# A change to a kernel

A Trainium2 kernel in raw Bass. Each change is traced through the code before it is run; then its result is given, and at the end why.

## The inputs

From the reference program:

~~~python
D_MODEL = 1024
BATCH = 1
SEQ = 256
DEPTH = 2
N_A_LAYERS = DEPTH // 2
N_B_LAYERS = DEPTH - N_A_LAYERS
N_DENSE = (DEPTH + 1) // 2
N_MOE = DEPTH // 2
DN_HEADS = 8
DN_DK = 128
DN_DV = 128
DN_CONV = 4
DN_CHUNK = 64
SW_Q_HEADS = 16
SW_KV_HEADS = 4
SW_HEAD_DIM = 64
SW_WINDOW = 128
SW_BLOCK = 128
D_FF = 2816
N_EXPERTS = 8
TOP_K = 2
D_EXPERT = 2816
DEEP_ALPHA = (2 * DEPTH) ** 0.25
DEEP_BETA = (8 * DEPTH) ** -0.25
LN_EPS = 1e-5
RMS_EPS = 1e-6
kernel_name = "yoco_deltanet_swa_sink_alibi_moe_deepnorm"
_drawn_inputs = setup_inputs
def setup_inputs(seed: int = 0) -> dict:
    key = jax.random.key(seed)
    ks = jax.random.split(key, 20)
    f32 = jnp.float32
    D = D_MODEL
    def nrm(k, shape, scale):
        return jax.random.normal(k, shape, f32) * scale
    dn_in_width = 2 * DN_HEADS * DN_DK + 2 * DN_HEADS * DN_DV + 2 * DN_HEADS
    dt = jnp.exp(jax.random.uniform(ks[3], (N_A_LAYERS, DN_HEADS), f32,
                                    math_log(1e-3), math_log(1e-1)))
    dt_bias = dt + jnp.log(-jnp.expm1(-dt))
    n_kv = SW_KV_HEADS * SW_HEAD_DIM
    w_k = nrm(ks[7], (D, n_kv), D ** -0.5)
    w_v = nrm(ks[8], (D, n_kv), D ** -0.5 * DEEP_BETA)
    return {
        "x": jax.random.normal(ks[0], (BATCH, SEQ, D), f32),
        "dn_w_in": nrm(ks[1], (N_A_LAYERS, D, dn_in_width), D ** -0.5),
        "dn_conv_w": nrm(ks[2], (N_A_LAYERS, DN_CONV, 2 * DN_HEADS * DN_DK + DN_HEADS * DN_DV), DN_CONV ** -0.5),
        "dn_a_log": jnp.log(jax.random.uniform(ks[4], (N_A_LAYERS, DN_HEADS), f32, 1.0, 16.0)),
        "dn_dt_bias": dt_bias,
        "dn_norm_w": 1.0 + nrm(ks[5], (N_A_LAYERS, DN_DV), 0.02),
        "dn_w_out": nrm(ks[6], (N_A_LAYERS, DN_HEADS * DN_DV, D), (DN_HEADS * DN_DV) ** -0.5 * DEEP_BETA),
        "w_kv_shared": jnp.concatenate([w_k, w_v], axis=1),
        "sw_w_q": nrm(ks[9], (N_B_LAYERS, D, SW_Q_HEADS * SW_HEAD_DIM), D ** -0.5),
        "sw_sinks": nrm(ks[10], (N_B_LAYERS, SW_Q_HEADS), 1.0),
        "sw_w_out": nrm(ks[11], (N_B_LAYERS, SW_Q_HEADS * SW_HEAD_DIM, D), (SW_Q_HEADS * SW_HEAD_DIM) ** -0.5 * DEEP_BETA),
        "ffn_w_gu": nrm(ks[12], (N_DENSE, D, 2 * D_FF), D ** -0.5),
        "ffn_w_down": nrm(ks[13], (N_DENSE, D_FF, D), D_FF ** -0.5 * DEEP_BETA),
        "moe_w_router": nrm(ks[14], (N_MOE, D, N_EXPERTS), D ** -0.5),
        "moe_w_gu": nrm(ks[15], (N_MOE, N_EXPERTS, D, 2 * D_EXPERT), D ** -0.5),
        "moe_w_down": nrm(ks[16], (N_MOE, N_EXPERTS, D_EXPERT, D), D_EXPERT ** -0.5 * DEEP_BETA),
        "ln_g": 1.0 + nrm(ks[17], (DEPTH, 2, D), 0.02),
        "ln_b": nrm(ks[18], (DEPTH, 2, D), 0.02),
    }
def setup_inputs(seed=0):
    import zlib
    import numpy as np
    out = dict(_drawn_inputs(seed))
    spreads = {}
    factors = {'dn_norm_w': 8.0, 'sw_sinks': 4.658}
    for name, (base, spread) in spreads.items():
        noise = np.random.default_rng([zlib.crc32(name.encode()), seed]).standard_normal(out[name].shape)
        drawn = base * np.exp(spread * noise) if base else spread * noise
        out[name] = __import__('jax').numpy.asarray(drawn.astype(out[name].dtype))
    for name, factor in factors.items():
        out[name] = (out[name] * factor).astype(out[name].dtype)
    return out
~~~

## The kernel

This version passes the check below. Parts that the changes do not touch are left out, as marked.

~~~python
from contextlib import ExitStack
import concourse.bass as bass
from concourse import mybir
ALU = mybir.AluOpType
ACT = mybir.ActivationFunctionType
AX = mybir.AxisListType
F32 = mybir.dt.float32
F32R = mybir.dt.float32r
U32 = mybir.dt.uint32
I32 = mybir.dt.int32
P = 128
BIG = 1.0e30
# ... lines 13 to 15 left out
AHEAD = 3
def trunk(nc, x_in, w_in, conv_w, a_log, dt_bias, norm_w, w_out, w_kv, w_q, sinks, w_o, w_gu, w_down,
          w_router, moe_gu, moe_down, ln_g, ln_b, out):
    _, T, D = x_in.shape
    NB = T // P
    KD = D // P
    H = a_log.shape[1]
    DK = P
    TAPS = conv_w.shape[1]
    QKV = conv_w.shape[2] // P
# ... lines 26 to 28 left out
    HD = w_kv.shape[1] // (2 * HKV)
    FF = w_down.shape[1]
    FC = FF // 256
    E = w_router.shape[2]
    ALPHA = float(4 ** 0.25)
# ... lines 34 to 40 left out
    U_Q = U_KV + 2
    U_O = U_Q + 4
    U_MOE = U_O + 4
    CHUNKS = FF // 512 + 1
    GU_E = 4 * (CHUNKS - 1) + 2
# ... lines 46 to 52 left out
    with ctx:
        def sb(name, shape, dt=F32, where=None):
            return (where or ctx).enter_context(nc.sbuf_tensor(name, shape, dt))
        def sem(name):
            return ctx.enter_context(nc.semaphore(name))
# ... lines 58 to 63 left out
        ident = sb("ident", [P, P])
        ones = sb("ones", [P, P])
        tri_incl = sb("tri_incl", [P, P])
# ... lines 67 to 71 left out
        ps = ctx.enter_context(nc.psum_tensor("ps", [P, 8, 512], F32))
# ... lines 73 to 113 left out
        with ExitStack() as a:
# ... lines 115 to 121 left out
            oT_lo = sb("oT_lo", [P, KD, T], F32R, where=a)
# ... lines 123 to 128 left out
        xg = sb("xg", [P, D])
        xg_hi = sb("xg_hi", [P, KD, P], F32R)
        xg_lo = sb("xg_lo", [P, KD, P], F32R)
        sgE = sb("sgE", [P, 2, 512])
        actE = sb("actE", [P, 2, 512])
        hE_hi = sb("hE_hi", [P, 2 * FC, P], F32R)
# ... lines 135 to 165 stand in the diff
        hi_ready, lo_ready, unit_used = sem("hi_ready"), sem("lo_ready"), sem("unit_used")
        x_here, small_here, bcast_here = sem("x_here"), sem("small_here"), sem("bcast_here")
        ln_here, sink_here = sem("ln_here"), sem("sink_here")
        consts = sem("consts")
        turned, turn_hi, turn_lo = sem("turned"), sem("turn_hi"), sem("turn_lo")
        ln_var, ln_rstd, ln_done = sem("ln_var"), sem("ln_rstd"), [sem(f"ln_done{b}") for b in range(NB)]
        conv_step, tap_ready, silu_done = sem("conv_step"), sem("tap_ready"), sem("silu_done")
        z_done, cw_turned, cw_here = sem("z_done"), sem("cw_turned"), sem("cw_here")
        ab_cut, ab_mm, ab_here = sem("ab_cut"), sem("ab_mm"), sem("ab_here")
        g_act, g_dve, g_pe = sem("g_act"), sem("g_dve"), sem("g_pe")
        block0_done, x_scaled = sem("block0_done"), sem("x_scaled")
        q_turned, q_squared, k_squared, ss_here, rk_here = (
            sem(n) for n in ("q_turned", "q_squared", "k_squared", "ss_here", "rk_here"))
        kv_turned, kv_taken = sem("kv_turned"), sem("kv_taken")
        gdiff, gmin, decay_here, dmul = sem("gdiff"), sem("gmin"), sem("decay_here"), sem("dmul")
        kback, kback_taken = sem("kback"), sem("kback_taken")
        kk_mm, kk_taken, kq_taken, kq_decayed = (sem(n) for n in ("kk_mm", "kk_taken", "kq_taken", "kq_decayed"))
        kscaled, qg_here = sem("kscaled"), sem("qg_here")
        inv_id, inv_p, inv_pc, inv_r, inv_rc = (sem(f"inv_{n}") for n in ("id", "p", "pc", "r", "rc"))
        scan_mm, scan_ev = sem("scan_mm"), sem("scan_ev")
        o_mm, o_sq, o_ms, o_rms, o_done = (sem(f"o_{n}") for n in ("mm", "sq", "ms", "rms", "done"))
        zn_done = sem("zn_done")
        ffn_silu, ffn_act, ffn_hi, ffn_lo = sem("ffn_silu"), sem("ffn_act"), sem("ffn_hi"), sem("ffn_lo")
        kB_act, kB_dve, vB_here, qB_here = sem("kB_act"), sem("kB_dve"), sem("vB_here"), sem("qB_here")
# ... lines 190 to 200 stand in the diff
        y_out, y_there, y_free = sem("y_out"), sem("y_there"), sem("y_free")
        picked_here = [sem(f"picked_here{b}") for b in range(NB)]
        out_done = sem("out_done")
        dve_chain, act_chain, pool_chain = sem("dve_chain"), sem("act_chain"), sem("pool_chain")
# ... lines 205 to 207 left out
        z_v = w_in[0][:, QKV * P:QKV * P + D].rearrange("(a k p) (c n) -> a c p k n", p=P, k=4, n=512)
        out_v = w_out[0].rearrange("(u k p) n -> u p k n", p=P, k=2)
        gu_v = columns(w_gu[0], 0, 2 * FF, 256)
        down_v = w_down[0].rearrange("(u k p) n -> u p k n", p=P, k=2)
        kv_v = columns(w_kv, 0, 2 * HKV * HD, 256)
# ... lines 213 to 221 stand in the diff
        def slot(buf, j):
            return buf[:, j % (RAW if buf is raw else CUT), :]
        def xT_part(buf, s):
            return buf[:, 4 * (s % 2):4 * (s % 2) + 4, (s // 2) * P:(s // 2) * P + P]
        @block.sync
        def _(sp_):
            def load(j, it, src, view, **dims):
# ... lines 229 to 274 left out
            sp_.wait_ge(route_here, 1)
# ... lines 276 to 278 left out
            for b in range(NB):
                sp_.wait_ge(ln_done[b], 4)
# ... lines 281 to 283 left out
        def _(pool):
            n = [0]
            def link(ins):
                n[0] += 1
                ins.then_inc(pool_chain, 1)
            def settle():
                pool.wait_ge(pool_chain, n[0])
            def select(t, op, fill, base, pattern, mult):
                settle()
                link(pool.affine_select(out=t, in_=t, compare_op=op, fill=fill, base=base,
                                        pattern=pattern, channel_multiplier=mult))
# ... lines 295 to 325 left out
            pool.sem_inc(consts, 1)
# ... lines 327 to 334 left out
            for gr in range(4):
                s = slice(4 * gr, 4 * gr + 4)
                pool.tensor_tensor(Nm[:, s, :], Nm[:, s, :],
                                   nbeta[:, gr // 2, 4 * (gr % 2):4 * (gr % 2) + 4].unsqueeze(2).to_broadcast([P, 4, P]),
                                   ALU.mult).then_inc(dmul, 1)
# ... lines 340 to 342 left out
            for c, s in ((0, egl), (1, eg)):
                pool.tensor_tensor(kt[:, c, :, :], kt[:, c, :, :],
                                   s[:, :].unsqueeze(2).to_broadcast([P, H, P]), ALU.mult).then_inc(kscaled, 1)
            for gr in range(4):
                s = slice(4 * gr, 4 * gr + 4)
                pool.wait_ge(kq_taken, gr + 1)
                pool.tensor_tensor(DT[:, s, :], DT[:, s, :], Tm[:, s, :], ALU.mult).then_inc(kq_decayed, 1)
            pool.wait_ge(g_act, 7)
            pool.wait_ge(kk_mm, 4)
            pool.tensor_tensor(conv[:, 0:H, P:T], conv[:, 0:H, P:T], eG[:, :, :], ALU.mult).then_inc(qg_here, 1)
            pool.wait_ge(z_done, 4)
            pool.wait_ge(bcast_here, 48)
            for b in range(NB):
                v = zn[:, b, :].rearrange("p (h d) -> p h d", h=H)
                pool.tensor_tensor(v, v, nw[:, :].unsqueeze(1).to_broadcast([P, H, P]), ALU.mult).then_inc(zn_done, 1)
# ... lines 358 to 360 left out
            def norm(i):
                for b in range(NB):
                    pool.wait_ge(ln_var, 2 * i + b + 1)
                    rsqrt(lnrs[:, b:b + 1], lnve[:, b:b + 1]).then_inc(ln_rstd, 1)
                if i < 3:
                    pool.wait_ge(ln_done[0], i + 1)
# ... lines 367 to 384 stand in the diff
            norm(1)
            link(pool.memset(kT2[64:128, :, 0, :], 0.0))
            link(pool.memset(kT2[0:64, :, 1, :], 0.0))
            settle()
            pool.dma_start(sk[:, :], sinks[0].partition_broadcast(P)).then_inc(sink_here, 16)
            for c, (base, op) in enumerate(((0, ALU.is_ge), (P, ALU.is_gt), (0, ALU.is_ge))):
                d = dist[:, c * P:(c + 1) * P]
                link(pool.iota(d, [[-1, P]], base=base, channel_multiplier=1, allow_small_or_imprecise_dtypes=True))
                if c == 1:
                    select(d, ALU.is_gt, BIG, 0, [[1, P]], -1)
                else:
                    select(d, ALU.is_ge, BIG, 0, [[-1, P]], 1)
# ... lines 397 to 414 stand in the diff
                for s in range(E * p + E - 1, E * p + E + 1):
                    pool.wait_ge(y_there, 16 * s)
                    pool.sem_inc(y_free, 1)
            pool.sem_inc(y_free, 1)
            gathers(0)
            pool.wait_ge(route_here, 1)
# ... lines 421 to 427 stand in the diff
                                            bass.IndirectOffsetOnAxis(ap=row[:, i, b, :], axis=0)
                                            ).then_inc(picked_here[b], 16)
            norm(3)
# ... lines 431 to 439 left out
        def _(act):
# ... lines 441 to 447 left out
            def copy(dst, src, scale=1.0):
                return act.activation(dst, src, ACT.Copy, scale=scale)
            def turn(i):
                for s in range(4):
                    act.wait_ge(turned, 4 * i + s + 1)
                    copy(xT_part(xT_hi, s), ps[:, 4 + s, :].rearrange("p (k t) -> p k t", k=4)).then_inc(turn_hi, 1)
            act.dma_start(wab[:, :, :], w_in[0][:, QKV * P + D:].rearrange("(k p) n -> p k n", p=P)).then_inc(wab_here, 16)
            act.dma_start(cw_rows[:, :], conv_w[0].rearrange("a (c p) -> (a c) p", p=P)).then_inc(small_here, 16)
            act.wait_ge(wab_here, 16)
            copy(wab_hi[:, :, :], wab[:, :, :]).then_inc(ab_cut, 1)
# ... lines 458 to 460 left out
            copy(cw[:, :], ps[:, 0, 0:TAPS * QKV]).then_inc(cw_here, 1)
# ... lines 462 to 464 left out
            def project(u):
                used(U_QKV + u)
                for m in range(2):
                    t = 2 * u + m
                    act.activation(conv[:, t, :], ps[:, t % 4, 0:T], ACT.Copy,
                                   scale=cw[:, (TAPS - 1) * QKV + t:(TAPS - 1) * QKV + t + 1]).then_inc(tap_ready, 1)
# ... lines 471 to 484 left out
            act.activation(sp[0][:, :, :], ab[:, :, 0:H], ACT.Exp, scale=-1.0).then_inc(g_act, 1)
# ... lines 486 to 541 left out
            def take(first, end):
                for i, (dst, bank) in list(enumerate(scan_moves()))[first:end]:
                    act.wait_ge(scan_mm, i + 1)
                    act.activation(dst, ps[:, bank, :].rearrange("p (h c) -> p h c", h=4), ACT.Copy,
                                   scale=-1.0 if i in (2, 3) else 1.0).then_inc(scan_ev, 1)
# ... lines 547 to 580 left out
            for m in range(2):
                copy(kT2[0:64, 2 * m, 0, :], ps[0:64, m, 0:T]).then_inc(kB_act, 1)
                copy(kT2[64:128, 2 * m, 1, :], ps[0:64, m, 0:T]).then_inc(kB_act, 1)
            cut_hi(U_KV + 1 + AHEAD)
            def queries(u):
                used(U_Q + u)
                for m in range(2):
                    copy(qT[:, 2 * u + m, :], ps[:, Q_BANK[u % 2], m * T:(m + 1) * T],
                         scale=float(HD) ** -0.5).then_inc(qB_here, 1)
            def exps(gi):
# ... lines 591 to 597 left out
                act.activation(ske[:, st, :, :], ske[:, st, :, :], ACT.Exp).then_inc(sc_exp, 1)
            def turn_probs(gi):
                for r in range(3):
                    n_ = 3 * gi + r
                    act.wait_ge(pt_mm, n_ + 1)
                    copy(pT[:, 4 * r:4 * r + 4, :], ps[:, 4 + n_ % 2, :].rearrange("p (h q) -> p h q", h=4)).then_inc(pt_taken, 1)
            def attended(gi):
                act.wait_ge(pv_mm, gi + 1)
                copy(oT_hi[:, 2 * gi:2 * gi + 2, :], ps[:, 6, :].rearrange("p (k t) -> p k t", k=2)).then_inc(pv_hi, 1)
# ... lines 607 to 622 left out
            exps(3)
            attended(2)
            cut_hi(U_O + 0 + AHEAD)
            turn_probs(3)
# ... lines 627 to 640 stand in the diff
                    for i in range(2):
                        act.wait_ge(xg_turned, 2 * s + i + 1)
                        copy(xg_hi[:, 4 * i:4 * i + 4, :], ps[:, 6 + i, :].rearrange("p (k s) -> p k s", k=4)).then_inc(xg_hi_here, 1)
                def round_h(s, c):
                    act.wait_ge(ff_turned, CHUNKS * s + c + 1)
                    n_ = 4 if c < CHUNKS - 1 else 2
                    copy(hE_hi[:, 4 * c:4 * c + n_, :], ps[:, 6 + c % 2, 0:n_ * P].rearrange("p (m s) -> p m s", m=n_)).then_inc(h_hi, 1)
                def turn_of(it, last):
                    for b in range(2):
                        s = E * p + b + 2 * it
                        for l in range(PER_E):
# ... lines 652 to 657 stand in the diff
                                    used(j, it)
                                    act.activation(sgE[:, c % 2, 0:256], ps[:, 2 * (c % 2), 0:256], ACT.Silu).then_inc(silu_here, 1)
                                elif c < CHUNKS - 1 and t == 0 and a == 1:
                                    used(j, it)
# ... lines 662 to 664 left out
                            elif l == GU_E:
                                round_h(s, CHUNKS - 2)
                            elif l == GU_E + 2:
                                round_h(s, CHUNKS - 1)
                            elif l == GU_E + 5:
                                if not (last and b == 1):
                                    round_xg(s + 1)
                            elif l == PER_E - 1:
                                act.wait_ge(y_free, s + 1)
                                used(j, it)
                                copy(ysb[:, :], ps[:, 4:6, :].rearrange("p b n -> p (b n)")).then_inc(y_out, 1)
                                act.wait_ge(y_out, s + 2)
                                act.dma_start(ys_v[p][b + 2 * it], ysb[:, :]).then_inc(y_there, 16)
                if p:
                    for l in range(AHEAD):
# ... lines 680 to 687 stand in the diff
            experts(0)
            act.wait_ge(route_here, 1)
            full = act.value_load(cint[0:1, 0:1], min_val=0, max_val=T)
            with act.If(full > P):
                experts(1)
        @block.vector
        def _(dve):
            n = [0]
            def link(ins):
                n[0] += 1
                ins.then_inc(dve_chain, 1)
            def settle():
                dve.wait_ge(dve_chain, n[0])
            def step(ins):
                link(ins)
                settle()
            def cut_lo(j, it=0):
                dve.wait_ge(hi_ready, j + 1 + PER_IT * it)
                dve.tensor_tensor(slot(lo, j), slot(raw, j), slot(hi, j).bitcast(F32), ALU.subtract).then_inc(lo_ready, 1)
            def used(j, it=0):
                dve.wait_ge(unit_used, j + 1 + PER_IT * it)
            def turn(i):
                for s in range(4):
                    dve.wait_ge(turn_hi, 4 * i + s + 1)
                    dve.tensor_tensor(xT_part(xT_lo, s), ps[:, 4 + s, :].rearrange("p (k t) -> p k t", k=4),
                                      xT_part(xT_hi, s).bitcast(F32), ALU.subtract).then_inc(turn_lo, 1)
            def norm(i, bank, last=None):
                for b in range(NB):
# ... lines 716 to 725 left out
                    settle()
                    step(dve.bn_aggr(bnmv[:, b, :], bnst[:, b, :, :].rearrange("p q s -> p (q s)")))
                    dve.tensor_scalar(lnve[:, b:b + 1], bnmv[:, b, 1:2], 1e-5, None, ALU.add).then_inc(ln_var, 1)
                    if b == 0:
                        dve.wait_ge(ln_here, 32 * (i + 1))
                    step(dve.scalar_tensor_tensor(out=x[:, b, :], in0=x[:, b, :], scalar=bnmv[:, b, 0:1], in1=lng[:, :],
                                                  op0=ALU.subtract, op1=ALU.mult))
                    dve.wait_ge(ln_rstd, 2 * i + b + 1)
                    dve.scalar_tensor_tensor(out=x[:, b, :], in0=x[:, b, :], scalar=lnrs[:, b:b + 1], in1=lnb[:, :],
                                             op0=ALU.mult, op1=ALU.add).then_inc(ln_done[b], 1)
            def over(v, width=P):
                return v.unsqueeze(2).to_broadcast([P, v.shape[1], width])
# ... lines 738 to 744 stand in the diff
            cut_lo(0)
            cut_lo(1)
            cut_lo(2)
            dve.wait_ge(cw_here, 1)
            def project(u):
                for d in range(1, TAPS):
                    for m in range(2):
# ... lines 752 to 757 left out
                        dve.scalar_tensor_tensor(out=conv[:, t, d:T], in0=ps[:, t % 4, 0:T - d], scalar=cw[:, w:w + 1],
                                                 in1=conv[:, t, d:T], op0=ALU.mult, op1=ALU.add).then_inc(conv_step, 1)
# ... lines 760 to 768 left out
            dve.scalar_tensor_tensor(out=sp[2][:, :, :], in0=sp[1][:, :, :], scalar=-1.0, in1=sp[1][:, :, :],
                                     op0=ALU.mult, op1=ALU.max).then_inc(g_dve, 1)
# ... lines 771 to 773 left out
            dve.tensor_scalar(sp[4][:, :, :], sp[3][:, :, :], 1.0, None, ALU.add).then_inc(g_dve, 1)
# ... lines 775 to 787 left out
            dve.scalar_tensor_tensor(out=g[:, :, :], in0=sp[1][:, :, :], scalar=-1.0,
                                     in1=ea[:, :].unsqueeze(1).to_broadcast([P, NB, H]),
                                     op0=ALU.mult, op1=ALU.mult).then_inc(g_dve, 1)
# ... lines 791 to 794 left out
            dve.tensor_tensor(sp[0][:, 0, :], ps[:, 6, 2 * H:3 * H], G[:, 0, :], ALU.subtract).then_inc(g_dve, 1)
            project(6)
            for gr in range(4):
                s = slice(4 * gr, 4 * gr + 4)
                dve.wait_ge(g_pe, 2 + gr)
                dve.tensor_tensor(Nm[:, s, :], ps[:, 4 + gr, :].rearrange("p (h c) -> p h c", h=4),
                                  over(G[:, gr // 2, 4 * (gr % 2):4 * (gr % 2) + 4]), ALU.subtract).then_inc(gdiff, 1)
# ... lines 802 to 818 left out
            for i in range(8):
# ... lines 820 to 824 left out
                src = ps[:, 4 + gr, :].rearrange("p (h d) -> p h d", h=4)
# ... lines 826 to 920 left out
            dve.wait_ge(consts, 4)
            def scores(gi):
# ... lines 923 to 940 left out
                dve.tensor_tensor(ske[:, st, :, :], skb, smax[:, st, :, :], ALU.subtract).then_inc(sc_max, 1)
            def probs(gi):
# ... lines 943 to 947 left out
                dve.tensor_tensor(sS[:, st, :, P:3 * P], sS[:, st, :, P:3 * P], over(sinv[:, st, 1, :], 2 * P),
                                  ALU.mult).then_inc(sc_prob, 1)
            def attended(gi):
                dve.wait_ge(pv_hi, gi + 1)
                s = slice(2 * gi, 2 * gi + 2)
                dve.tensor_tensor(oT_lo[:, s, :], ps[:, 6, :].rearrange("p (k t) -> p k t", k=2),
                                  oT_hi[:, s, :].bitcast(F32), ALU.subtract).then_inc(pv_lo, 1)
# ... lines 955 to 958 left out
            cut_lo(U_Q + 1 + AHEAD)
# ... lines 960 to 962 left out
            cut_lo(U_Q + 2 + AHEAD)
# ... lines 964 to 966 left out
            cut_lo(U_Q + 3 + AHEAD)
            attended(2)
            probs(3)
            cut_lo(U_O + 0 + AHEAD)
# ... lines 971 to 1031 stand in the diff
                    for i in range(2):
                        dve.wait_ge(xg_hi_here, 2 * s + i + 1)
                        dve.tensor_tensor(xg_lo[:, 4 * i:4 * i + 4, :], ps[:, 6 + i, :].rearrange("p (k s) -> p k s", k=4),
                                          xg_hi[:, 4 * i:4 * i + 4, :].bitcast(F32), ALU.subtract).then_inc(xg_here, 1)
                def rest_h(s, c):
                    dve.wait_ge(h_hi, CHUNKS * s + c + 1)
                    n_ = 4 if c < CHUNKS - 1 else 2
                    dve.tensor_tensor(hE_lo[:, 4 * c:4 * c + n_, :], ps[:, 6 + c % 2, 0:n_ * P].rearrange("p (m s) -> p m s", m=n_),
                                      hE_hi[:, 4 * c:4 * c + n_, :].bitcast(F32), ALU.subtract).then_inc(h_here, 1)
                def turn_of(it, last):
                    for b in range(2):
                        s = E * p + b + 2 * it
                        for l in range(PER_E):
                            j = base + PER_E * b + l
                            if l < GU_E:
                                c, t, a = chunk_unit(l)
                                if c == CHUNKS - 1 and a == 1:
                                    used(j, it)
                                    dve.wait_ge(silu_here, CHUNKS * s + c + 1)
                                    dve.tensor_tensor(actE[:, c % 2, 0:256], sgE[:, c % 2, 0:256], ps[:, 2 * (c % 2), 256:512],
                                                      ALU.mult).then_inc(act_here, 1)
                                elif c < CHUNKS - 1 and t == 1 and a == 1:
                                    used(j, it)
                                    dve.wait_ge(silu_here, CHUNKS * s + c + 1)
                                    dve.tensor_tensor(actE[:, c % 2, :], sgE[:, c % 2, :], ps[:, 2 * (c % 2) + 1, :],
                                                      ALU.mult).then_inc(act_here, 1)
                            if not (last and PER_E * b + l + AHEAD >= PER_IT):
                                cut_lo(j + AHEAD, it)
                            if l < GU_E:
                                if 1 <= c < CHUNKS - 1 and t == 1 and a == 0:
                                    rest_h(s, c - 1)
                            elif l == GU_E:
                                rest_h(s, CHUNKS - 2)
                            elif l == GU_E + 2:
                                rest_h(s, CHUNKS - 1)
                            elif l == GU_E + 5:
# ... lines 1068 to 1077 stand in the diff
            experts(0)
            full = dve.value_load(cint[0:1, 0:1], min_val=0, max_val=T)
            with dve.If(full > P):
                experts(1)
            dve.wait_ge(x_scaled, 1)
            for b in range(NB):
                dve.wait_ge(picked_here[b], 32)
                for i in range(2):
                    step(dve.scalar_tensor_tensor(out=x[:, b, :], in0=picked[:, b, i, :], scalar=gw[:, b, 2 + i:3 + i],
                                                  in1=x[:, b, :], op0=ALU.mult, op1=ALU.add))
            norm(3, None)
        @block.tensor
        def _(pe):
            def mm(dst, lhsT, rhs, start, stop):
                return pe.matmul(dst, lhsT, rhs, start=start, stop=stop)
            def ready(j, it=0):
                pe.wait_ge(lo_ready, j + 1 + PER_IT * it)
            def turn(i, src, made=None):
                for s in range(4):
                    if made is not None:
                        made(s)
                    for q in range(4):
                        last = pe.transpose(ps[:, 4 + s, q * P:(q + 1) * P], src(s // 2, 4 * (s % 2) + q), ident[:, :])
                    last.then_inc(turned, 1)
            def turn_x(i, norms):
                turn(i, lambda b, k: x[:, b, k * P:(k + 1) * P],
                     lambda s: pe.wait_ge(ln_done[s // 2], norms) if s % 2 == 0 else None)
            def turned_in(i):
                pe.wait_ge(turn_lo, 4 * i + 4)
# ... lines 1107 to 1153 left out
            def small_product(dst, w_hi, w_lo):
                for k in range(KD):
                    mm(dst, w_hi[:, k, :], xT_hi[:, k, :], k == 0, False)
                    mm(dst, w_hi[:, k, :], xT_lo[:, k, :], False, False)
                    last = mm(dst, w_lo[:, k, :], xT_hi[:, k, :], False, k == KD - 1)
                return last
# ... lines 1160 to 1286 left out
            for c in range(FC):
                if c >= 3:
                    pe.wait_ge(ffn_act, c - 2)
                for t in range(2):
                    bank = 2 * (c % 3) + t
# ... lines 1292 to 1346 left out
            pe.wait_ge(consts, 4)
# ... lines 1348 to 1356 left out
            pe.wait_ge(sc_bias, 4)
            pe.wait_ge(qB_here, 8)
            project_out(0)
            attend(3)
# ... lines 1361 to 1393 stand in the diff
                            last = pe.transpose(ps[:, 6 + i, q * P:(q + 1) * P], xg[:, k * P:(k + 1) * P], ident[:, :])
                        last.then_inc(xg_turned, 1)
                def turn_h(s, c):
                    pe.wait_ge(act_here, CHUNKS * s + c + 3)
                    pe.wait_ge(h_here, CHUNKS * s + c + 1)
                    for m in range(4 if c < CHUNKS - 1 else 2):
                        last = pe.transpose(ps[:, 6 + c % 2, m * P:(m + 1) * P], actE[:, c % 2, m * P:(m + 1) * P], ident[:, :])
                    last.then_inc(ff_turned, 1)
                def turn_of(it, final):
                    for b in range(2):
                        s = E * p + b + 2 * it
                        for l in range(PER_E):
# ... lines 1406 to 1424 left out
                            else:
                                d = l - GU_E
                                pe.wait_ge(h_here, CHUNKS * s + d // 2 + 3)
                                if d == 0:
                                    pe.wait_ge(y_out, s + 1)
# ... lines 1430 to 1432 left out
                                for kk in range(2):
                                    k = 2 * d + kk
                                    for n_, (h, w) in enumerate(((hE_hi, w_hi), (hE_hi, w_lo), (hE_lo, w_hi))):
                                        for i in range(2):
                                            last = mm(ps[:, 4 + i, :], h[:, k, :], w[:, kk, i * 512:(i + 1) * 512],
                                                      k == 0 and n_ == 0, k == 2 * FC - 1 and n_ == 2)
                                last.then_inc(unit_used, 1)
                                if d == 1:
                                    turn_h(s, CHUNKS - 1)
# ... lines 1442 to 1449 stand in the diff
            experts(0)
            full = pe.value_load(cint[0:1, 0:1], min_val=0, max_val=T)
            with pe.If(full > P):
# ... lines 1453 to 1468 left out
~~~

## The check

Each version is built for the chip and then run in the instruction-level simulator with its race detector on. The run must end, and the outputs must be finite and agree with the reference within bounds. A version can fail by a data race, a semaphore race, a deadlock, NaN or inf, wrong values, a read of memory that it has not written, or a refusal by the build. The simulator fills memory that was never written with NaN and refuses most reads of bytes that still belong to an earlier tile.

## Change 1, to the kernel above

~~~diff
--- before.py
+++ after.py
@@ -135,31 +135,26 @@
         hE_lo = sb("hE_lo", [P, 2 * FC, P], F32R)
         ysb = sb("ysb", [P, D])
         picked = sb("picked", [P, NB, 2, D])
-        oneh = sb("oneh", [P, NB, E, P])
-        iota = sb("iota", [P, 2, P])
-        token = sb("token", [P, NB])
+        xTf = sb("xTf", [P, KD, T])
+        oneh = sb("oneh", [P, NB, P])
+        iota = sb("iota", [P, P])
         first_row = sb("first_row", [P, E])
-        idx = sb("idx", [P, 2, E], I32)
         prow = sb("prow", [P, 2, NB, E])
         psum_row = sb("psum_row", [P, 2, NB, 1])
         row = sb("row", [P, 2, NB, 1], I32)
-        tri_strict = sb("tri_strict", [P, P])
         wr = sb("wr", [P, KD, E])
-        wr_hi = sb("wr_hi", [P, KD, E], F32R)
-        wr_lo = sb("wr_lo", [P, KD, E], F32R)
-        rev = sb("rev", [P, E])
-        lgT = sb("lgT", [E, T])
-        lg = sb("lg", [P, NB, E])
-        lg2 = sb("lg2", [P, NB, E])
-        eq = sb("eq", [P, NB, E])
-        oh1 = sb("oh1", [P, NB, E])
-        oh2 = sb("oh2", [P, NB, E])
+        before = sb("before", [P, E, E])
+        beaten = sb("beaten", [P, NB * E, 2 * E])
+        tied = sb("tied", [P, NB * E, E])
+        lgs = sb("lgs", [P, NB, E])
+        rank = sb("rank", [P, NB, E])
+        pick = sb("pick", [P, 2, NB, E])
+        top = sb("top", [P, 2, NB, E])
+        m12 = sb("m12", [P, 2, NB, 1])
         sel = sb("sel", [P, NB, E])
-        m1 = sb("m1", [P, NB, 1])
-        m2 = sb("m2", [P, NB, 1])
-        rr = sb("rr", [P, NB, 1])
         gw = sb("gw", [P, NB, 4])
-        pos = sb("pos", [P, NB, E])
+        place = sb("place", [P, NB, E])
+        rowno = sb("rowno", [P, NB, E])
         cmax = sb("cmax", [P, 1])
         cint = sb("cint", [P, 1], I32)
         raw_in = [sem(f"raw_in{i}") for i in range(RAW)]
@@ -190,11 +185,10 @@
         sc_mm, sc_max, sc_exp, sc_prob = sem("sc_mm"), sem("sc_max"), sem("sc_exp"), sem("sc_prob")
         pt_mm, pt_taken, pv_mm, pv_hi, pv_lo = (sem(f"{n}") for n in ("pt_mm", "pt_taken", "pv_mm", "pv_hi", "pv_lo"))
         sc_bias = sem("sc_bias")
-        lgT_here, wab_here, wr_here = sem("lgT_here"), sem("wab_here"), sem("wr_here")
-        wr_cut, lg_mm, sel_here, w2_here = (sem(n) for n in ("wr_cut", "lg_mm", "sel_here", "w2_here"))
+        wab_here, wr_here = sem("wab_here"), sem("wr_here")
+        xT_act, xT_dve, lg_mm, sel_here, w2_here = (sem(n) for n in ("xT_act", "xT_dve", "lg_mm", "sel_here", "w2_here"))
         w2_arg, pos_mm, route_here = (sem(n) for n in ("w2_arg", "pos_mm", "route_here"))
-        xs_there, oneh_here, idx_mm, idx_here, row_here = (
-            sem(n) for n in ("xs_there", "oneh_here", "idx_mm", "idx_here", "row_here"))
+        oneh_here, row_here, xe_clear, dispatched = (sem(n) for n in ("oneh_here", "row_here", "xe_clear", "dispatched"))
         gathered, xg_turned, xg_hi_here, xg_here = (sem(n) for n in ("gathered", "xg_turned", "xg_hi_here", "xg_here"))
         silu_here, act_here, ff_turned, h_hi, h_here = (sem(n) for n in ("silu_here", "act_here", "ff_turned", "h_hi", "h_here"))
         ys_clear = sem("ys_clear")
@@ -213,9 +207,9 @@
         q_v = columns(w_q[0], 0, D, 256)
         o_v = w_o[0].rearrange("(u k p) n -> u p k n", p=P, k=2)
         mgu_v = moe_gu[0].rearrange("e (a k p) n -> a e p k n", p=P, k=4)
-        xs = nc.dram_tensor("xs", [T, D], F32).ap()
+        xe = nc.dram_tensor("xe", [E * 2 * P, D], F32).ap()
         ys = nc.dram_tensor("ys", [E * 2 * P, D], F32).ap()
-        xs_v = xs.rearrange("(b p) d -> b p d", p=P)
+        xe_v = xe.rearrange("(e q s) d -> q e s d", q=2, s=P)
         ys_v = ys.rearrange("(e q s) d -> q e s d", q=2, s=P)
         mdown_v = moe_down[0].rearrange("e (u k p) n -> u e p k n", p=P, k=2)
         block = ctx.enter_context(nc.Block())
@@ -367,18 +361,15 @@
                     pool.wait_ge(ln_done[1], i + 1)
                     load_ln((i + 1) // 2, (i + 1) % 2)
             norm(0)
-            link(pool.memset(tri_strict[:, :], 1.0))
-            select(tri_strict[:, :], ALU.is_gt, 0.0, 0, [[1, P]], -1)
-            for i in range(2):
-                link(pool.iota(iota[:, i, :], [[1, P]], base=i * P, channel_multiplier=0,
-                               allow_small_or_imprecise_dtypes=True))
-            link(pool.memset(oneh[:, 0, :, :], 0.0))
+            link(pool.memset(before[:, :, :], 1.0))
+            select(before[:, :, :], ALU.is_gt, 0.0, 0, [[1, E], [-1, E]], 0)
+            link(pool.iota(iota[:, :], [[1, P]], base=1, channel_multiplier=0, allow_small_or_imprecise_dtypes=True))
+            link(pool.memset(xTf[:, 0:4, :], 0.0))
             settle()
-            pool.dma_start(ys_v[1].rearrange("e s d -> s e d"),
-                           oneh[:, 0, :, :].rearrange("p e s -> p (e s)").unsqueeze(1).to_broadcast([P, E, D])).then_inc(ys_clear, 16)
-            link(pool.iota(token[:, :], [[P, NB]], base=0, channel_multiplier=1, allow_small_or_imprecise_dtypes=True))
-            link(pool.iota(first_row[:, :], [[2 * P, E]], base=0, channel_multiplier=0, allow_small_or_imprecise_dtypes=True))
-            link(pool.iota(rev[:, :], [[-1, E]], base=E, channel_multiplier=0, allow_small_or_imprecise_dtypes=True))
+            zeros = xTf[:, 0:4, :].rearrange("p k t -> p (k t)").unsqueeze(1)
+            pool.dma_start(xe.rearrange("(r s) d -> s r d", s=P), zeros.to_broadcast([P, 2 * E, D])).then_inc(xe_clear, 16)
+            pool.dma_start(ys_v[1].rearrange("e s d -> s e d"), zeros.to_broadcast([P, E, D])).then_inc(ys_clear, 16)
+            link(pool.iota(first_row[:, :], [[2 * P, E]], base=-1, channel_multiplier=0, allow_small_or_imprecise_dtypes=True))
             pool.dma_start(wr[:, :, :], w_router[0].rearrange("(k p) e -> p k e", p=P)).then_inc(wr_here, 16)
             settle()
             pool.sem_inc(consts, 1)
@@ -397,18 +388,19 @@
             settle()
             pool.sem_inc(consts, 1)
             norm(2)
+            pool.wait_ge(xe_clear, 16)
+            pool.wait_ge(row_here, 1)
+            for b in range(NB):
+                for i in range(2):
+                    pool.indirect_dma_start(xe, bass.IndirectOffsetOnAxis(ap=row[:, i, b, :], axis=0), x[:, b, :], None
+                                            ).then_inc(dispatched, 16)
+            pool.wait_ge(dispatched, 32 * NB)
             def gathers(p):
-                if p:
-                    pool.wait_ge(ys_clear, 16)
                 for e in range(E):
                     s = E * p + e
-                    pool.wait_ge(idx_here, 2 * p + min(e, 1) + 1)
-                    if s == 0:
-                        pool.wait_ge(xs_there, 16 * NB)
-                    else:
+                    if s:
                         pool.wait_ge(xg_turned, 2 * s)
-                    pool.indirect_dma_start(xg[:, :], None, xs, bass.IndirectOffsetOnAxis(ap=idx[:, p, e:e + 1], axis=0)
-                                            ).then_inc(gathered, 16)
+                        pool.dma_start(xg[:, :], xe_v[p][e]).then_inc(gathered, 16)
                     if e >= 2:
                         pool.wait_ge(y_there, 16 * (s - 1))
                         pool.sem_inc(y_free, 1)
@@ -421,7 +413,7 @@
             full = pool.value_load(cint[0:1, 0:1], min_val=0, max_val=T)
             with pool.If(full > P):
                 gathers(1)
-            pool.wait_ge(row_here, 1)
+            pool.wait_ge(ys_clear, 16)
             for b in range(NB):
                 for i in range(2):
                     pool.indirect_dma_start(picked[:, b, i, :], None, ys,
@@ -627,14 +619,11 @@
             attended(3)
             for u in range(1, 4):
                 cut_hi(U_O + u + AHEAD)
-            act.wait_ge(wr_here, 16)
-            copy(wr_hi[:, :, :], wr[:, :, :]).then_inc(wr_cut, 1)
-            for b in range(NB):
-                act.wait_ge(ln_done[b], 3)
-                act.dma_start(xs_v[b], x[:, b, :]).then_inc(xs_there, 16)
-            turn(4)
-            act.wait_ge(w2_arg, 1)
-            act.activation(gw[:, :, 1:2], gw[:, :, 0:1], ACT.Exp).then_inc(w2_here, 1)
+            def xT_copy(i):
+                act.wait_ge(turned, 16 + i + 1)
+                copy(xT_part(xTf, i), ps[:, 4 + i, :].rearrange("p (k t) -> p k t", k=4)).then_inc(xT_act, 1)
+            for i in range(3):
+                xT_copy(i)
             def experts(p):
                 base = U_MOE + p * E * PER_E
                 def round_xg(s):
@@ -652,6 +641,9 @@
                             j = base + PER_E * b + l
                             if not (last and PER_E * b + l + AHEAD >= PER_IT):
                                 cut_hi(j + AHEAD, it)
+                            if p == 0 and last and b == 0 and l == GU_E + 8:
+                                act.wait_ge(dispatched, 32 * NB)
+                                copy(x[:, :, :], x[:, :, :], scale=ALPHA).then_inc(x_scaled, 1)
                             if l < GU_E:
                                 c, t, a = chunk_unit(l)
                                 if c == CHUNKS - 1 and a == 1:
@@ -680,8 +672,8 @@
                         cut_hi(base + l)
                 round_xg(E * p)
                 if p == 0:
-                    act.wait_ge(xs_there, 16 * NB)
-                    copy(x[:, :, :], x[:, :, :], scale=ALPHA).then_inc(x_scaled, 1)
+                    act.wait_ge(w2_arg, 1)
+                    act.activation(gw[:, :, 1:2], gw[:, :, 0:1], ACT.Exp).then_inc(w2_here, 1)
                 with act.Fori(0, TURNS - 1) as it:
                     turn_of(it, False)
                 turn_of(TURNS - 1, True)
@@ -738,7 +730,6 @@
             dve.sem_inc(conv_step, 12)
             dve.sem_inc(act_here, 2)
             dve.sem_inc(h_here, 2)
-            dve.sem_inc(y_out, 1)
             dve.wait_ge(ab_cut, 1)
             dve.tensor_tensor(wab_lo[:, :, :], wab[:, :, :], wab_hi[:, :, :].bitcast(F32), ALU.subtract).then_inc(ab_cut, 1)
             turn(0)
@@ -971,61 +962,55 @@
             attended(3)
             cut_lo(U_O + 1 + AHEAD)
             norm(2, 0, U_O + 3)
-            dve.wait_ge(wr_cut, 1)
-            dve.tensor_tensor(wr_lo[:, :, :], wr[:, :, :], wr_hi[:, :, :].bitcast(F32), ALU.subtract).then_inc(wr_cut, 1)
-            turn(4)
-            dve.wait_ge(lg_mm, 1)
-            dve.tensor_copy(lgT[:, :], ps[0:E, 0, 0:T]).then_inc(lgT_here, 1)
+            dve.wait_ge(turned, 20)
+            dve.tensor_copy(xT_part(xTf, 3), ps[:, 7, :].rearrange("p (k t) -> p k t", k=4)).then_inc(xT_dve, 1)
+            each = [P, NB, E]
+            square = [P, NB * E, E]
+            other = lgs[:, :, :].unsqueeze(2).to_broadcast([P, NB, E, E])
+            own = lgs[:, :, :].unsqueeze(3).to_broadcast([P, NB, E, E])
+            def by_block(t):
+                return t.rearrange("p (b e) f -> p b e f", b=NB)
+            dve.wait_ge(consts, 3)
             dve.wait_ge(lg_mm, 2)
-            step(dve.tensor_copy(lg[:, :, :], ps[:, 0, 0:2 * E].rearrange("p (b e) -> p b e", b=NB)))
-            def first_max(src, m, oh):
-                bc = [P, NB, E]
-                step(dve.tensor_reduce(m[:, :, :], src[:, :, :], AX.X, ALU.max))
-                step(dve.tensor_tensor(eq[:, :, :], src[:, :, :], m[:, :, :].to_broadcast(bc), ALU.is_equal))
-                step(dve.tensor_tensor(eq[:, :, :], eq[:, :, :], rev[:, :].unsqueeze(1).to_broadcast(bc), ALU.mult))
-                step(dve.tensor_reduce(rr[:, :, :], eq[:, :, :], AX.X, ALU.max))
-                step(dve.tensor_tensor(oh[:, :, :], eq[:, :, :], rr[:, :, :].to_broadcast(bc), ALU.is_equal))
-            dve.wait_ge(consts, 3)
-            first_max(lg, m1, oh1)
-            step(dve.scalar_tensor_tensor(out=lg2[:, :, :], in0=oh1[:, :, :], scalar=-3.0e38, in1=lg[:, :, :],
-                                          op0=ALU.mult, op1=ALU.add))
-            first_max(lg2, m2, oh2)
-            dve.tensor_tensor(gw[:, :, 0:1], m2[:, :, :], m1[:, :, :], ALU.subtract).then_inc(w2_arg, 1)
-            dve.tensor_tensor(sel[:, :, :], oh1[:, :, :], oh2[:, :, :], ALU.add).then_inc(sel_here, 1)
-            dve.wait_ge(w2_here, 1)
-            step(dve.tensor_scalar(gw[:, :, 2:3], gw[:, :, 1:2], 1.0, None, ALU.add))
-            step(dve.reciprocal(gw[:, :, 2:3], gw[:, :, 2:3]))
-            step(dve.tensor_tensor(gw[:, :, 3:4], gw[:, :, 1:2], gw[:, :, 2:3], ALU.mult))
+            step(dve.tensor_copy(lgs[:, :, :], ps[:, 4, 0:NB * E].rearrange("p (b e) -> p b e", b=NB)))
+            link(dve.tensor_tensor(by_block(tied[:, :, :]), other, own, ALU.is_equal))
+            link(dve.tensor_tensor(by_block(beaten[:, :, 0:E]), other, own, ALU.is_gt))
+            settle()
+            step(dve.tensor_tensor(by_block(beaten[:, :, E:2 * E]), by_block(tied[:, :, :]),
+                                   before[:, :, :].unsqueeze(1).to_broadcast([P, NB, E, E]), ALU.mult))
+            step(dve.tensor_reduce(rank[:, :, :], by_block(beaten[:, :, :]), AX.X, ALU.add))
+            dve.tensor_scalar(sel[:, :, :], rank[:, :, :], 2.0, None, ALU.is_lt).then_inc(sel_here, 1)
+            dve.wait_ge(sel_here, 1)
             dve.wait_ge(pos_mm, 1)
-            step(dve.scalar_tensor_tensor(out=lg2[:, :, :], in0=ps[:, 1, 0:2 * E].rearrange("p (b e) -> p b e", b=NB),
-                                          scalar=1.0, in1=sel[:, :, :], op0=ALU.add, op1=ALU.mult))
-            step(dve.tensor_scalar(pos[:, :, :], lg2[:, :, :], -1.0, None, ALU.add))
-            dve.wait_ge(ys_clear, 16)
-            def slot_tokens(p):
-                for b in range(NB):
-                    last = dve.tensor_scalar(oneh[:, b, 0, :], iota[:, p, :], pos[:, b, 0:1], None, ALU.is_equal)
-                last.then_inc(oneh_here, 1)
-                for b in range(NB):
-                    last = dve.tensor_tensor(oneh[:, b, 1:E, :], iota[:, p, :].unsqueeze(1).to_broadcast([P, E - 1, P]),
-                                             over(pos[:, b, 1:E]), ALU.is_equal)
-                last.then_inc(oneh_here, 1)
-                dve.wait_ge(idx_mm, 2 * p + 1)
-                dve.tensor_copy(idx[:, p, 0:1], ps[:, 2, 0:1]).then_inc(idx_here, 1)
-                dve.wait_ge(idx_mm, 2 * p + 2)
-                dve.tensor_copy(idx[:, p, 1:E], ps[:, 3, 0:E - 1]).then_inc(idx_here, 1)
-            slot_tokens(0)
-            step(dve.tensor_reduce(cmax[:, :], ps[:, 1, 2 * E:3 * E], AX.X, ALU.max))
-            dve.tensor_copy(cint[:, :], cmax[:, :]).then_inc(route_here, 1)
-            for u in range(2, 4):
-                cut_lo(U_O + u + AHEAD)
-            step(dve.tensor_tensor(lg2[:, :, :], pos[:, :, :], first_row[:, :].unsqueeze(1).to_broadcast([P, NB, E]), ALU.add))
-            for i, oh in enumerate((oh1, oh2)):
-                link(dve.tensor_tensor(prow[:, i, :, :], oh[:, :, :], lg2[:, :, :], ALU.mult))
-            settle()
-            for i in range(2):
-                link(dve.tensor_reduce(psum_row[:, i, :, :], prow[:, i, :, :], AX.X, ALU.add))
-            settle()
-            dve.tensor_copy(row[:, :, :, :], psum_row[:, :, :, :]).then_inc(row_here, 1)
+            step(dve.tensor_tensor(place[:, :, :], ps[:, 5, 0:NB * E].rearrange("p (b e) -> p b e", b=NB), sel[:, :, :], ALU.mult))
+            for b in range(NB):
+                last = dve.tensor_scalar(oneh[:, b, :], iota[:, :], place[:, b, 0:1], None, ALU.is_equal)
+            last.then_inc(oneh_here, 1)
+            cut_lo(U_O + 2 + AHEAD)
+            def route():
+                for i in range(2):
+                    link(dve.tensor_scalar(pick[:, i, :, :], rank[:, :, :], float(i), None, ALU.is_equal))
+                link(dve.tensor_tensor(rowno[:, :, :], place[:, :, :], first_row[:, :].unsqueeze(1).to_broadcast(each), ALU.add))
+                settle()
+                for i in range(2):
+                    link(dve.tensor_tensor(prow[:, i, :, :], pick[:, i, :, :], rowno[:, :, :], ALU.mult))
+                    link(dve.tensor_tensor(top[:, i, :, :], pick[:, i, :, :], lgs[:, :, :], ALU.mult))
+                dve.wait_ge(pos_mm, 2)
+                link(dve.tensor_reduce(cmax[:, :], ps[:, 5, 2 * E:3 * E], AX.X, ALU.max))
+                settle()
+                dve.sem_inc(y_out, 1)
+                for i in range(2):
+                    link(dve.tensor_reduce(psum_row[:, i, :, :], prow[:, i, :, :], AX.X, ALU.add))
+                    link(dve.tensor_reduce(m12[:, i, :, :], top[:, i, :, :], AX.X, ALU.add))
+                dve.tensor_copy(cint[:, :], cmax[:, :]).then_inc(route_here, 1)
+                settle()
+                dve.tensor_copy(row[:, :, :, :], psum_row[:, :, :, :]).then_inc(row_here, 1)
+                dve.tensor_tensor(gw[:, :, 0:1], m12[:, 1, :, :], m12[:, 0, :, :], ALU.subtract).then_inc(w2_arg, 1)
+                cut_lo(U_O + 3 + AHEAD)
+                dve.wait_ge(w2_here, 1)
+                step(dve.tensor_scalar(gw[:, :, 2:3], gw[:, :, 1:2], 1.0, None, ALU.add))
+                step(dve.reciprocal(gw[:, :, 2:3], gw[:, :, 2:3]))
+                step(dve.tensor_tensor(gw[:, :, 3:4], gw[:, :, 1:2], gw[:, :, 2:3], ALU.mult))
             def experts(p):
                 base = U_MOE + p * E * PER_E
                 def rest_xg(s):
@@ -1068,10 +1053,11 @@
                                 if not (last and b == 1):
                                     rest_xg(s + 1)
                 if p:
-                    slot_tokens(p)
                     for l in range(AHEAD):
                         cut_lo(base + l)
                 rest_xg(E * p)
+                if p == 0:
+                    route()
                 with dve.Fori(0, TURNS - 1) as it:
                     turn_of(it, False)
                 turn_of(TURNS - 1, True)
@@ -1361,33 +1347,43 @@
             project_out(1)
             pe.wait_ge(pv_lo, HKV)
             to_tokens([U_O + 2, U_O + 3], 4, 2, False, True, halves(0), oT_hi, oT_lo, True)
-            turn_x(4, 3)
-            turned_in(4)
-            pe.wait_ge(wr_cut, 2)
-            small_product(ps[0:E, 0, 0:T], wr_hi, wr_lo).then_inc(lg_mm, 1)
-            pe.wait_ge(lgT_here, 1)
+            def logits(b):
+                for k in range(KD):
+                    last = mm(ps[:, 4, E * b:E * b + E], xTf[:, k, b * P:(b + 1) * P], wr[:, k, :], k == 0, k == KD - 1)
+                last.then_inc(lg_mm, 1)
+            def turn_block(b):
+                pe.wait_ge(ln_done[b], 3)
+                for i in range(2):
+                    for q in range(4):
+                        k = 4 * i + q
+                        last = pe.transpose(ps[:, 4 + 2 * b + i, q * P:(q + 1) * P], x[:, b, k * P:(k + 1) * P], ident[:, :])
+                    last.then_inc(turned, 1)
+            turn_block(0)
+            pe.wait_ge(wr_here, 16)
+            pe.wait_ge(xT_act, 2)
+            logits(0)
+            turn_block(1)
+            pe.wait_ge(xT_act, 3)
+            pe.wait_ge(xT_dve, 1)
+            logits(1)
+            pe.wait_ge(sel_here, 1)
+            mm(ps[:, 5, 0:E], tri_incl[:, :], sel[:, 0, :], True, True)
+            mm(ps[:, 5, E:2 * E], tri_incl[:, :], sel[:, 1, :], True, False)
+            mm(ps[:, 5, E:2 * E], ones[:, :], sel[:, 0, :], False, True).then_inc(pos_mm, 1)
             for b in range(NB):
-                last = pe.transpose(ps[:, 0, E * b:E * (b + 1)], lgT[:, b * P:(b + 1) * P], ident[0:E, 0:E])
-            last.then_inc(lg_mm, 1)
-            pe.wait_ge(sel_here, 1)
-            pe.wait_ge(consts, 3)
-            mm(ps[:, 1, 0:E], tri_strict[:, :], sel[:, 0, :], True, True)
-            mm(ps[:, 1, E:2 * E], tri_strict[:, :], sel[:, 1, :], True, False)
-            mm(ps[:, 1, E:2 * E], ones[:, :], sel[:, 0, :], False, True)
-            for b in range(NB):
-                last = mm(ps[:, 1, 2 * E:3 * E], ones[:, :], sel[:, b, :], b == 0, b == 1)
+                last = mm(ps[:, 5, 2 * E:3 * E], ones[:, :], sel[:, b, :], b == 0, b == 1)
             last.then_inc(pos_mm, 1)
-            def slot_tokens(p):
-                for bank, e0, e1 in ((2, 0, 1), (3, 1, E)):
-                    pe.wait_ge(oneh_here, 2 * p + min(e0, 1) + 1)
-                    for e in range(e0, e1):
-                        for b in range(NB):
-                            last = mm(ps[:, bank, e - e0:e - e0 + 1], oneh[:, b, e, :], token[:, b:b + 1], b == 0, b == NB - 1)
-                    last.then_inc(idx_mm, 1)
+            pe.wait_ge(oneh_here, 1)
+            for i in range(2):
+                for q in range(4):
+                    k = 4 * i + q
+                    for b in range(NB):
+                        last = mm(ps[:, 6 + i, q * P:(q + 1) * P], x[:, b, k * P:(k + 1) * P], oneh[:, b, :], b == 0, b == 1)
+                last.then_inc(xg_turned, 1)
             def experts(p):
                 base = U_MOE + p * E * PER_E
                 def turn_xg(s):
-                    pe.wait_ge(gathered, 16 * (s + 1))
+                    pe.wait_ge(gathered, 16 * s)
                     for i in range(2):
                         for q in range(4):
                             k = 4 * i + q
@@ -1442,8 +1438,8 @@
                                 if d == 4 and not (final and b == 1):
                                     pe.wait_ge(h_here, CHUNKS * s + CHUNKS + 2)
                                     turn_xg(s + 1)
-                slot_tokens(p)
-                turn_xg(E * p)
+                if p:
+                    turn_xg(E * p)
                 with pe.Fori(0, TURNS - 1) as it:
                     turn_of(it, False)
                 turn_of(TURNS - 1, True)
~~~

### Trace

1. Hunks in the diff's order.
- 135: drops `oneh` [P,NB,E,P], `token`, `idx`, `tri_strict`, `wr_hi/lo`, `lg*`; adds `xTf` [P,KD,T], a small `oneh`, `before`, `beaten`, `tied`, `rank`, `pick`, `top`, `place`, `rowno`.
- 190: semaphores `xT_act`, `xT_dve`, `xe_clear`, `dispatched` replace `xs_there`, `idx_*`, `wr_cut`, `lgT_here`.
- 213: DRAM `xe` [2048, D] replaces `xs`.
- 367: Pool zeroes `xTf[:, 0:4, :]` and two DMAs spread it over `xe` and `ys_v[1]`.
- 397, 421: Pool scatters `x` into `xe`, then loads `xg` from `xe_v`; its `ys_clear` wait moves to after `gathers(1)`.
- 627, 652, 680: ACT copies three transposed parts into `xTf`; the scaling of `x` moves into the last turn.
- 738, 971, 1068: DVE computes ranks; the first `y_out` increment moves into `route()`.
- 1361, 1442: PE uses banks 4 to 7 for transposes, 4 for logits, 5 for counts, 6 and 7 for expert 0's rows.

2. Space. `xTf` adds 8·256·4 = 8192 bytes per partition. `oneh` falls from 2·8·128·4 = 8192 to 1024, `iota` from 1024 to 512, and `tri_strict` gives back 512. `beaten` is 1024 and `tied` 512. Net growth is small, so no sum is needed.

3. Shapes. `zeros` is 4·256 = 1024 = D elements per partition, broadcast to [P,16,D] against `xe` as (r=16, s=128). `by_block(beaten)` is [P,2,8,16], reduced over X into `rank` [P,2,8]. `before[e,f]` keeps 1 where e − f > 0, so a tie is lost only to a lower-numbered expert. Ranks 0 and 1 are the top two. `place` is an inclusive count times `sel`; `iota` starts at 1 and `first_row` at −1, so row = 256e + place − 1. Rows of distinct tokens of one expert are distinct, as the Trainium skill's DMA page requires of a scatter. The arithmetic closes.

4. Gather counts. Expert 0 is made by PE matmuls against `oneh`, whose two banks raise `xg_turned` to 1 and 2. For s=1 Pool waits `xg_turned` 2, loads, and `gathered` becomes 16; `turn_xg(1)` waits 16. For s=4 Pool waits 8, and the load brings 64; PE waits 64. For s=7 both sides meet at 112. In pass 1, s=8 is loaded and PE waits 128, which is eight loads. The counts agree.

5. Can dispatch deadlock? Pool needs `row_here`, set in `route()` after `rest_xg(0)`. That needs `xg_hi_here` 2, from ACT's `round_xg(0)`, which needs `xg_turned` 2 from PE. PE's expert-0 matmuls need only `oneh_here`. Four scatters give 64 = `32 * NB`. `w2_arg` is also set in `route()`, before `w2_here` is awaited. No cycle appears.

6. `y_out`. DVE raises it to 1 after `settle()` covers the `cmax` read of bank 5; the bank 4 read was a `step`. PE waits `y_out` 1 before the first down product into banks 4 and 5. ACT's own increment can only follow those products, so its wait for 2 needs both. This ordering holds.

7. Scaling of `x`. ACT waits `dispatched` 64 before overwriting it. PE's reads of `x` for expert 0 finished before `xg_turned` 2, which ACT awaited in `round_xg(0)`. Closed.

8. Banks around the logits. `logits(0)` writes bank 4 after `xT_act` 2, when ACT has left banks 4 and 5. `turn_block(1)` uses 6 and 7, and `logits(1)` waits for `xT_act` 3 and `xT_dve` 1. The later start in bank 4 clears bits only after the first group is finished. These accesses are ordered.

9. Counts in bank 5. The third matmul, into `ps[:, 5, E:2 * E]`, carries `.then_inc(pos_mm, 1)`. PE then issues two matmuls to `ps[:, 5, 2 * E:3 * E]` with no wait. DVE does `dve.wait_ge(pos_mm, 1)` and reads `ps[:, 5, 0:NB * E]`. Columns 0 to 15 and 16 to 23 are disjoint, but is the bank? The Trainium skill's PSUM page says a TensorE write and a VectorE read in the same bank and quadrant at once collide, disjoint columns included. Only `pos_mm` 2 would separate them, and DVE waits for that later, in `route()`. So a bank conflict is possible here. Whether the detector works by bank or by byte cannot be seen from the code.

10. Source bytes of the clearing DMAs. Pool does `pool.memset(xTf[:, 0:4, :], 0.0)`, settles, then starts the `xe` DMA (+16 on `xe_clear`) and the `ys_v[1]` DMA (+16 on `ys_clear`). Both read `xTf[:, 0:4, :]`. ACT later runs `xT_copy(0)`, whose destination `xT_part(xTf, 0)` is `xTf[:, 0:4, 0:128]`, and `xT_copy(2)`, which writes `xTf[:, 0:4, 128:256]`. Are these writes behind both DMA completions?

11. ACT waits only for `turned` 17. That comes from `turn_block(0)`, which waits for `ln_done[0]` 3. `ln_done` follows Pool's `ln_rstd` increments, and those follow the issue of the DMAs, not their completion. The only printed waits on the clears are `pool.wait_ge(xe_clear, 16)` after `norm(2)`, and `pool.wait_ge(ys_clear, 16)` after the experts. The former releases the scatters and what follows them on Pool's queue, the latter `picked` and `norm(3)`. No printed path leads from either to ACT's copies. Before the change, DVE waited for `ys_clear` before writing `oneh`, the source at that time; that wait is removed and has no counterpart.

12. Could later Pool DMAs supply the order? `wr_here` is awaited by PE only after `turn_block(0)`, so it does not hold `xT_copy(0)`. `sink_here` belongs to a later Pool DMA, but the Trainium skill's DMA page says that DMAs on one queue are not ordered in completion, and that only the full semaphore count says a transfer is over. The read of `xTf` by an 8 MiB clear therefore stays unordered with the ACT write. ACT lines before the hunk are left out, but `xe_clear` is a new name and the diff shows its only waits.

13. Pass 1. The removed `if p: pool.wait_ge(ys_clear, 16)` leaves no direct wait on `ys_clear` before ACT's stores to `ys_v[1]` as well. That matters only if some expert has more than 128 tokens, against an average of 64, so it is probably not run.

14. Weighing. The unordered overwrite of `xTf` exists on every schedule in the dependency graph and is met first, at `xT_copy(0)`. The bank 5 overlap comes next and is of the same class. In practice the clears may long be finished, so values would probably be right; a detector that treats the Pool queue as in order might miss the first fault. The forecast is a data race on `xTf`.

Verdict before the run: it fails with a data race (chance of passing: 17 in 100).

### Result

The version failed with a data race.

~~~text
PsumBankConflict: PSUM bank conflict (core 0): DVE READ(ps) and the earlier PE WRITE(ps) both use PSUM bank 5, partitions 0-31, and nothing orders them: the earlier instruction is PE instruction #3115 and engine DVE is only synchronized with PE instructions through #3113.
Prior Instruction I-9862 :  PE Matmult out=[dt.float32@ps_set+2576:[[4096, 128], [1, 8]]] in=[dt.float32@sel_set+8:[[16, 128], [1, 8]], dt.float32@ones_set:[[128, 128], [1, 128]]] start_tensor_calc=False stop_tensor_calc=True tile_size=(128, 128) tile_position=(0, 0)  update:S[pos_mm]++1
Current Instruction I-5203 : DVE TensorTensor wait:S[pos_mm]>=1 out=[dt.float32@place_set:[[16, 128], [1, 16]]] in=[dt.float32@ps_set+2560:[[4096, 128], [1, 16]], dt.float32@sel_set:[[16, 128], [1, 16]]] op=AluOpType.mult  update:S[dve_chain]++1
~~~

## Trying a fix

Step 9 found it. PE #3115 writes offset 2576, sixteen columns into bank 5, and raises `pos_mm` to 2. DVE's read of `place`'s input waits for 1, which covers PE only through #3113. That wait must be 2.

~~~diff
--- before.py
+++ after.py
@@ -982,5 +982,5 @@
             dve.tensor_scalar(sel[:, :, :], rank[:, :, :], 2.0, None, ALU.is_lt).then_inc(sel_here, 1)
             dve.wait_ge(sel_here, 1)
-            dve.wait_ge(pos_mm, 1)
+            dve.wait_ge(pos_mm, 2)
             step(dve.tensor_tensor(place[:, :, :], ps[:, 5, 0:NB * E].rearrange("p (b e) -> p b e", b=NB), sel[:, :, :], ALU.mult))
             for b in range(NB):
~~~

`pos_mm` 2 comes from the last matmul into bank 5 before the down products, and those wait for `y_out` 1, after both DVE reads. PE needs only `sel_here` to reach it, so no cycle appears. Other new bank reads wait for full groups. The `xTf` overwrite of steps 10 to 12 was not reported, perhaps because later Pool loads order the clears' reads. It, and pass 1 if it runs, remain the risk. Chance of passing: 76 in 100.

The patched version passed the check.

The run confirms that DVE's `place` read is race-free once it waits for `pos_mm` 2; the patched version was not run on a chip. The patch cures the fault. It gives up the overlap of making `place` while PE sums the totals, and leaves the wait in `route()` redundant. Dropping the third matmul's increment and waiting for 1 in both places would give the same order. The forecast's remark on later Pool loads is a guess.

## Why change 1 failed

The deciding rule is the one of the Trainium skill's PSUM page that step 9 cites: two engines are kept apart by bank and quadrant, not by address. A wait on part of a run of matmuls orders the reader after those it counts, but does not keep it apart from later matmuls that still write that bank.

Before the change, all five matmuls also shared one bank, bank 1, but the only `pos_mm` increment followed the last of them.

A chip would be exposed too: the page gives `PSUM_COLLISION` and mostly wrong read data when the accesses overlap.

The trace in hindsight. The trace's verdict named the wrong place: it forecast a race on `xTf`. Step 9 had found the reported pair, and the message settles its doubt: the check works by bank.

Step 14 is false in "is met first, at `xT_copy(0)`": that copy precedes the `place` read through `xT_act`, `lg_mm`, `sel_here` and `pos_mm`, yet bank 5 was reported first.

Steps 11, 12 and 14 rested on printed waits with lines left out. Step 12 is right that completion on one queue is not ordered, but within one ring a later packet's write does come after an earlier packet's read. A later Pool load that DVE or ACT awaits could thus order the clears' reads. Whether one does so on every ring rests on lines left out. The patched version keeps the `xTf` lines and drew no report; the checker's reason is not shown.

Step 13's missing `ys_clear` wait also remains in the patched version; whether pass 1 ran is not shown.

To carry over. When a change signals part of a group of matmuls early, list every later TensorE write to the same PSUM bank and quadrant, disjoint columns included, and check that the reader's wait covers it or that the write is itself ordered after the read. Otherwise move it to another bank or quadrant that no other engine is using at that time.
